# A change to a kernel

A Trainium2 kernel in Tile for eight cores. Each change is traced through the code before it is run; then its result is given, and at the end why.

## The inputs

From the reference program:

~~~python
D_MODEL = 1024
BATCH = 1
SEQ = 1024
DEPTH = 2
GRID_W = 64
CTX_LEN = 256
N_MIXERS = 2
EXPAND = 2
D_INNER = EXPAND * D_MODEL
MLSTM_HEADS = 4
MLSTM_HEAD_DIM = D_INNER // MLSTM_HEADS
QKV_BLOCK = 4
CONV_W = 3
CHUNK = 64
POOL_WINDOWS = (2, 4, 8, 16)
POOL_GROUPS = len(POOL_WINDOWS)
POOL_GROUP_DIM = D_INNER // POOL_GROUPS
N_LAYERS_A = (DEPTH + 1) // 2
N_LAYERS_B = DEPTH // 2
EPS = 1e-6
kernel_name = "hybrid_mlstm_pool_diffusion_block"
_drawn_inputs = setup_float32
def setup_float32(seed: int = 0) -> dict:
    key = jax.random.key(0)
    ks = jax.random.split(key, 32)
    nrm = lambda k, shape, s: jax.random.normal(k, shape, jnp.float32) * s
    d, e, h = D_MODEL, D_INNER, MLSTM_HEADS
    na, nb = N_LAYERS_A, N_LAYERS_B
    b_gate = lambda k: jnp.concatenate([
        nrm(k, (na, h), 0.1),
        jnp.broadcast_to(jnp.linspace(3.0, 6.0, h, dtype=jnp.float32), (na, h)) + nrm(jax.random.fold_in(k, 1), (na, h), 0.1)], axis=-1)
    return {
        "x": nrm(ks[0], (BATCH, SEQ, d), 1.0),
        "c": nrm(ks[1], (BATCH, d), 1.0),
        "ctx": nrm(ks[2], (BATCH, CTX_LEN, d), 1.0),
        "c_ctx": nrm(ks[3], (d,), 1.0),
        "w_ada": nrm(ks[4], (DEPTH, d, 3 * d), d ** -0.5),
        "b_ada": nrm(ks[5], (DEPTH, 3 * d), 0.02),
        "a_norm_pre": 1.0 + nrm(ks[6], (na, d), 0.02),
        "a_norm_post": 1.0 + nrm(ks[7], (na, d), 0.02),
        "a_w_in": nrm(ks[8], (na, d, 3 * e), d ** -0.5),
        "a_conv_w": nrm(ks[9], (na, CONV_W, e), CONV_W ** -0.5),
        "a_conv_b": nrm(ks[10], (na, e), 0.02),
        "a_w_q": nrm(ks[11], (na, e // QKV_BLOCK, QKV_BLOCK, QKV_BLOCK), QKV_BLOCK ** -0.5),
        "a_w_k": nrm(ks[12], (na, e // QKV_BLOCK, QKV_BLOCK, QKV_BLOCK), QKV_BLOCK ** -0.5),
        "a_w_v": nrm(ks[13], (na, e // QKV_BLOCK, QKV_BLOCK, QKV_BLOCK), QKV_BLOCK ** -0.5),
        "a_w_gate_f": nrm(ks[14], (na, 3 * e, 2 * h), 0.5 * (3 * e) ** -0.5),
        "a_b_gate_f": b_gate(ks[15]),
        "a_w_gate_b": nrm(ks[16], (na, 3 * e, 2 * h), 0.5 * (3 * e) ** -0.5),
        "a_b_gate_b": b_gate(ks[17]),
        "a_head_norm": 1.0 + nrm(ks[18], (na, e), 0.02),
        "a_skip": 1.0 + nrm(ks[19], (na, e), 0.02),
        "a_w_out": nrm(ks[20], (na, e, d), e ** -0.5),
        "b_norm_pre": 1.0 + nrm(ks[21], (nb, d), 0.02),
        "b_norm_post": 1.0 + nrm(ks[22], (nb, d), 0.02),
        "b_w_in": nrm(ks[23], (nb, d, 2 * e), d ** -0.5),
        "b_w_pool": nrm(ks[24], (nb, POOL_GROUPS, POOL_GROUP_DIM, POOL_GROUP_DIM), POOL_GROUP_DIM ** -0.5),
        "b_pool_scale": 1.0 + nrm(ks[25], (nb, e), 0.1),
        "b_w_out": nrm(ks[26], (nb, e, d), e ** -0.5),
    }
def setup_float32(seed=0):
    import zlib
    import numpy as np
    out = dict(_drawn_inputs(seed))
    spreads = {}
    factors = {'a_norm_pre': 2.684,
     'a_norm_post': 5.355,
     'a_conv_b': 3.785,
     'a_head_norm': 8.0,
     'a_skip': 6.648,
     'b_norm_pre': 4.129,
     'b_norm_post': 5.766}
    for name, (base, spread) in spreads.items():
        noise = np.random.default_rng([zlib.crc32(name.encode()), seed]).standard_normal(out[name].shape)
        drawn = base * np.exp(spread * noise) if base else spread * noise
        out[name] = jnp.asarray(drawn.astype(out[name].dtype))
    for name, factor in factors.items():
        out[name] = (out[name] * factor).astype(out[name].dtype)
    return out
def setup_inputs():
    return {k: jnp.asarray(v).astype(jnp.bfloat16) for k, v in setup_float32(0).items()}
~~~

## The kernel

This version passes the check below. Parts that the changes do not touch are left out, as marked.

~~~python
import numpy as np
import ml_dtypes
from concourse import mybir, bass
from concourse.libnrt import (
    TRN2_NUM_CORES_PER_NODE,
    PhysicalAddress,
    get_dma_mask_from_physical,
    logical_to_physical_core_id,
)
from concourse.kernels.custom_comms.operand import DstId, remote_transfer
FP = mybir.dt.float32
BF = mybir.dt.bfloat16
ACTF = mybir.ActivationFunctionType
ALU = mybir.AluOpType
GROUPS = [list(range(8))]
HD = ("core_a", "core_b")
ALL = ("core_a", "core_b", "hbm")
EPS = 1e-6
WINS = (2, 4, 8, 16)
RING = 16
def input_shard_spec():
    return {
        "w_ada": (None, None, ALL),
        "b_ada": (None, ALL),
        "a_conv_w": (None, None, HD),
        "a_conv_b": (None, HD),
        "a_w_q": (None, HD, None, None),
        "a_w_k": (None, HD, None, None),
        "a_w_v": (None, HD, None, None),
        "a_head_norm": (None, HD),
        "a_skip": (None, HD),
    }
def _box(n, w):
    idx = np.arange(n)
    lo = np.clip(idx - w // 2, 0, n)
    hi = np.clip(idx + w - w // 2, 0, n)
    a = np.zeros((n, n), np.float32)
    for i in range(n):
        a[i, lo[i]:hi[i]] = 1.0
    return a, (hi - lo).astype(np.float32)
def _token(r, i):
    return 64 * r + i if i < 64 else 1023 - (64 * r + (i - 64))
# ... lines 43 to 57 left out
def _consts():
    i = np.arange(128)
    ident = np.eye(128, dtype=np.float32)
    trix = (i[:, None] <= i[None, :]).astype(np.float32)
    triy = (i[:, None] >= i[None, :]).astype(np.float32)
    mkx = np.where(trix > 0, 0.0, -1e30).astype(np.float32)
    mky = np.where(triy > 0, 0.0, -1e30).astype(np.float32)
    ox = [0, 5, 1, 2, 3, 4]
    oy = [5, 0, 6, 7, 8, 9, 4, 3, 2, 1]
    om = np.zeros((128, 64), np.float32)
    cm = np.full((128, 64), -1e30, np.float32)
# ... lines 69 to 73 left out
    gm = (i[:, None] // 4 == np.arange(32)[None, :]).astype(np.float32)
    ones = np.ones((128, 128), np.float32)
    return np.concatenate([ident, trix, triy, mkx, mky, om, cm, gm, ones], axis=1)
def _perms():
    def half_rev(n):
        m = np.eye(n)
        m[n // 2:, n // 2:] = np.eye(n // 2)[::-1]
        return m
    p16 = np.zeros((128, 32))
    p16[:32] = half_rev(32)
    return np.concatenate([np.eye(128), half_rev(128), p16], axis=1)
def kernel(tc, ins, outs):
# ... lines 86 to 89 left out
    cst_d = nc.inline_tensor(_consts(), name="cst_tab")
    cstb_d = nc.inline_tensor(_perms().astype(bf), name="cstb_tab")
    pm_d = nc.inline_tensor(pm_np.astype(bf), name="pm_tab")
    inv_d = nc.inline_tensor(inv_np.astype(np.float32), name="inv_tab")
# ... lines 94 to 97 left out
    row_d = nc.dram_tensor("row_scr", [32, 128], BF)
    from contextlib import ExitStack
    with ExitStack() as st:
# ... lines 101 to 103 left out
        def T(shape, dt, name, tag=None, bufs=1):
            return sb.tile(shape, dt, name=name, tag=tag or name, bufs=bufs)
        def MM(name="mm", dt=FP, shape=(128, 512)):
            return pp.tile(list(shape), dt, name=name, tag="mm")
        def SM(shape, dt=FP, name="sm"):
            return ps.tile(list(shape), dt, name=name, tag="sm")
        def W4(name, shape=(128, 2048)):
            return sb.tile(list(shape), BF, name=name, tag="w4", bufs=RING)
        def F2(name, dt=FP, n=644):
            return sb.tile([128, n], dt, name=name, tag="f2k", bufs=3)
        def B1(name, shape=(128, 644)):
            return sb.tile(list(shape), BF, name=name, tag="b1k", bufs=6)
        v, a, g, t, s = nc.vector, nc.scalar, nc.gpsimd, nc.tensor, nc.sync
        mult, add, sub, amax, amin = ALU.mult, ALU.add, ALU.subtract, ALU.max, ALU.min
        ev = [0]
        def evac(o, i):
            ev[0] ^= 1
            if ev[0]:
                v.tensor_copy(o, i)
            else:
                a.copy(o, i)
        pid_s = s.partition_id()
        par_s = pid_s % 2
        h_s = pid_s // 2
# ... lines 128 to 130 left out
        wada = [[W4(f"wada{l}{j}", (128, 4, 384)) for j in range(2)] for l in range(2)]
        def load_ada(e, l):
            src = ins["w_ada"][l].rearrange("(p k) n -> p k n", k=8)
            for j in range(2):
                e.dma_start(out=wada[l][j][:], in_=src[:, 4 * j:4 * j + 4, :])
        load_ada(a, 0)
        vr1 = T([16, 128], BF, "vr1")
        g.dma_start(out=vr1[0:6, :], in_=ins["b_ada"][:, :].flatten().rearrange("(k p) -> k p", p=128))
        g.dma_start(out=vr1[6:14, :], in_=ins["a_norm_pre"][0].rearrange("(k p) -> k p", p=128))
        cstb = T([128, 288], BF, "cstb")
        g.dma_start(out=cstb[:], in_=cstb_d[:, :])
        identb, perm2, perm32 = cstb[:, 0:128], cstb[:, 128:256], cstb[0:32, 256:288]
        xs = T([128, 4, 1024], BF, "xs", tag="nMall")
# ... lines 144 to 149 left out
        win = [[W4(f"win{n}{j}", (128, 4, 512)) for j in range(2)] for n in range(3)]
        def load_win(n):
            for j in range(2):
                s.dma_start(out=win[n][j][:], in_=wsrc[:, 4 * j:4 * j + 4, bass.ds(h_s * 512 + n * 2048, 512)])
        load_win(0)
        wqkv = T([128, 3, 4, 4], BF, "wqkv")
        for n, nm in enumerate(("a_w_q", "a_w_k", "a_w_v")):
            g.dma_start(out=wqkv[:, n], in_=ins[nm][0].rearrange("(c g) i o -> (g i) c o", c=4))
        cst = T([128, 7 * 128 + 32], FP, "cst")
        g.dma_start(out=cst[:], in_=cst_d[:, :])
        identf = cst[:, 0:128]
        trix, triy = cst[:, 128:256], cst[:, 256:384]
        mkx, mky = cst[:, 384:512], cst[:, 512:640]
        om, cm = cst[:, 640:704], cst[:, 704:768]
        gmask = cst[:, 768:800]
        ones = cst[:, 800:928]
        vr2 = T([64, 128], BF, "vr2")
        vofs = {"bada": 0, "npreA": 6}
        at = 0
        for nm, src in (
            ("cw", ins["a_conv_w"][0].flatten()), ("cb", ins["a_conv_b"][0]),
            ("hn", ins["a_head_norm"][0]), ("sk", ins["a_skip"][0]),
            ("npreB", ins["b_norm_pre"][0]),
            ("npostA", ins["a_norm_post"][0]), ("npostB", ins["b_norm_post"][0]),
            ("psc", ins["b_pool_scale"][0]),
        ):
            n = src.shape[0] // 128
            g.dma_start(out=vr2[at:at + n, :], in_=src.rearrange("(k p) -> k p", p=128))
# ... lines 178 to 183 left out
        wg = T([128, 2, 3, 4, 8], BF, "wg")
        for d, nm in enumerate(("a_w_gate_f", "a_w_gate_b")):
            for n in range(3):
                s.dma_start(
                    out=wg[:, d, n],
                    in_=ins[nm][0][bass.ds(h_s * 512 + n * 2048, 512), :].rearrange("(c p) j -> p c j", p=128))
        bg = T([128, 2, 8], BF, "bg")
        for d, nm in enumerate(("a_b_gate_f", "a_b_gate_b")):
            s.dma_start(out=bg[:, d, :], in_=ins[nm][0].partition_broadcast(128))
        load_win(1)
        load_win(2)
        load_ada(s, 1)
        nhalf = T([128, 8], FP, "nhalf")
        v.memset(nhalf[:], -0.5)
        def rstd_of(dst, ss, scale, bias):
            tmp = T(list(ss.shape), FP, "rsq", bufs=4)
            v.tensor_scalar(tmp[:], ss, scale, bias, mult, add)
            g.tensor_tensor(dst, tmp[:], nhalf[0:ss.shape[0], 0:ss.shape[1]], ALU.pow)
# ... lines 202 to 218 left out
        v.tensor_copy(vec[:, 0:14], vps[:, 0:14])
        def VC(nm, k=0, n=1):
            return vec[:, vofs[nm] + k:vofs[nm] + k + n]
        def ada(l):
            aps = SM([128, 3, 2], FP, f"aps{l}")
            for i in range(3):
                for k in range(8):
                    t.matmul(aps[:, i, :], lhsT=wada[l][k // 4][:, k % 4, i * 128:(i + 1) * 128], rhs=sc2[:, :, k],
                             start=k == 0, stop=k == 7)
            asn = T([128, 2, 3], FP, f"asn{l}")
            v.scalar_tensor_tensor(
                asn[:], aps[:].rearrange("p i c -> p c i"), 0.5,
                VC("bada", 3 * l, 3).unsqueeze(1).to_broadcast([128, 2, 3]), mult, add)
            arv = T([128, 8, 6], FP, f"arv{l}")
            with tc.collective(replica_groups=GROUPS, shared_outs=[arv[:]], sems=1) as cl:
                (r,) = cl.sems
                inc = cl.remote_dma_broadcast_einops(
                    arv[:], asn[:].rearrange("p c i -> p (c i)"), remote_sem=r, repeat="R p f -> S p R f")
                cl.wait_inc(r, inc, acquire=[arv[:]])
            ac = T([128, 2, 24], FP, f"ac{l}")
            v.tensor_copy(ac[:].rearrange("p c (r i) -> p c r i", i=3),
                          arv[:].rearrange("p r (c i) -> p c r i", c=2))
            return ac
        ada0 = ada(0)
        modA = T([128, 2, 8], FP, "modA")
        for c2 in range(2):
            v.scalar_tensor_tensor(modA[:, c2], ada0[:, c2, 8:16], 1.0, VC("npreA", 0, 8), add, mult)
        hs = T([128, 2, 8, 328], BF, "hs", tag="PT")
        hTa = T([128, 2, 8, 4, 82], BF, "hTa", tag="X3")
        hT = [hTa[:, j] for j in range(2)]
# ... lines 249 to 251 left out
        for j in range(2):
# ... lines 253 to 269 left out
            v.tensor_copy(hs[:, j, 2:8].rearrange("p (h q) f -> p h (q f)", q=2),
                          hs[:, j, 0:2].rearrange("p q f -> p (q f)").unsqueeze(1).to_broadcast([128, 3, 656]))
            hj = hT[j].rearrange("p r k f -> p r (k f)")
            with tc.collective(replica_groups=GROUPS, shared_outs=[hj], sems=1) as cl:
                (r,) = cl.sems
                inc = cl.remote_dma_broadcast_einops(hj, hs[:, j], remote_sem=r, rearrange="R p S f -> S p R f")
                cl.wait_inc(r, inc, acquire=[hj])
        vps2 = SM([128, 64], BF, "vps2")
        t.transpose(vps2[:], vr2[:], identb[0:64, 0:64])
        v.tensor_copy(vec[:, 16:80], vps2[:])
        blk = T([128, 12, 128], BF, "blk")
        for n in range(3):
# ... lines 282 to 285 left out
            v.tensor_scalar(wsc[:], wqkv[:, n], sc, None, mult)
# ... lines 287 to 292 left out
        wgf = wg[:, 0].rearrange("p n c (ty h) -> p (n c) h ty", ty=2)
        wgb = wg[:, 1].rearrange("p n c (ty h) -> p (n c) h ty", ty=2)
        tmpg = T([128, 12, 4, 2], FP, "tmpg")
        for d in range(2):
            qf, qb = (P0, P1) if d == 0 else (P1, P0)
            for ty in range(2):
                v.tensor_scalar(tmpg[:, :, :, ty], wgf[:, :, :, ty], qf, None, mult)
                v.scalar_tensor_tensor(wgo[:, :, :, d, ty], wgb[:, :, :, ty], qb, tmpg[:, :, :, ty], mult, add)
        bgo = T([128, 4, 2, 2], FP, "bgo")
        tmpb = T([128, 4, 2], FP, "tmpb")
        b4 = T([128, 2, 8], FP, "b4")
        v.tensor_scalar(b4[:], bg[:], 0.25, None, mult)
        bgf = b4[:, 0].rearrange("p (ty h) -> p h ty", ty=2)
        bgb = b4[:, 1].rearrange("p (ty h) -> p h ty", ty=2)
        for d in range(2):
            qf, qb = (P0, P1) if d == 0 else (P1, P0)
            v.tensor_scalar(tmpb[:], bgf, qf, None, mult)
# ... lines 310 to 325 left out
        cw = T([128, 2, 4], FP, "cw")
# ... lines 327 to 343 left out
        xm = T([128, 4, 644], BF, "xm")
        xc = T([128, 4, 642], BF, "xc")
        g.memset(xm[:, :, 0:1], 0.0)
        g.memset(xm[:, :, 130:131], 0.0)
        def xmt(c, i):
            q = 1 if i == 0 else 131 + (i - 1) * 128
            return xm[:, c, q:q + 128]
        def xct(c, i):
            q = 0 if i == 0 else 130 + (i - 1) * 128
            return xc[:, c, q:q + 128]
        mps = [MM(f"xmp{c}") for c in range(4)]
        for kh in range(2):
            for c in range(4):
                for kk in range(4):
                    k = kh * 4 + kk
                    t.matmul(mps[c][:].rearrange("p (r t) -> p r t", r=8), lhsT=win[0][kh][:, kk, c * 128:(c + 1) * 128],
                             rhs=hT[kh][:, :, kk, 0:64], start=k == 0, stop=k == 7)
        for c in range(4):
# ... lines 362 to 372 left out
            g.tensor_scalar(c1[:, 0:n], xm[:, c, 1:1 + n], VC("cw", 4 + c), VC("cb", c), mult, add)
            v.scalar_tensor_tensor(c1[:, 0:n], xm[:, c, 0:n], cw[:, 0, c:c + 1], c1[:, 0:n], mult, add)
# ... lines 375 to 377 left out
        AB = T([128, 8, 512], BF, "AB", tag="AB")
        Aq, Bq = AB[:, 0:4], AB[:, 4:8]
        def zog(c):
            zp, op = MM("zp"), MM("op")
            for n, o in ((1, zp), (2, op)):
                for k in range(8):
                    t.matmul(o[:].rearrange("p (r t) -> p r t", r=8), lhsT=win[n][k // 4][:, k % 4, c * 128:(c + 1) * 128],
                             rhs=hT[k // 4][:, :, k % 4, 0:64], start=k == 0, stop=k == 7)
            tz = B1("tz", (128, 512))
            to = B1("to", (128, 512))
            sz = B1("sz", (128, 512))
            a.activation(tz[:], zp[:], ACTF.Tanh, scale=0.5)
            a.activation(to[:], op[:], ACTF.Tanh, scale=0.5)
            v.scalar_tensor_tensor(sz[:], tz[:], 1.0, zp[:], add, mult)
            v.scalar_tensor_tensor(tz[:], to[:], 1.0, sz[:], add, mult)
            v.tensor_scalar(Aq[:, c], tz[:], hnq[:, c:c + 1], None, mult)
            v.scalar_tensor_tensor(Bq[:, c], xc[:, c, 130:642], skq[:, c:c + 1], sz[:], mult, mult)
        zog(0)
        zog(1)
# ... lines 397 to 410 left out
        with tc.collective(replica_groups=GROUPS, shared_outs=[grv[:]], sems=1) as cl:
            (r,) = cl.sems
            inc = cl.remote_dma_broadcast_einops(
                grv[:], gsn[:].rearrange("p h q t j -> p (h q) (t j)"), remote_sem=r, rearrange="R p S f -> S p R f")
            cl.wait_inc(r, inc, acquire=[grv[:]])
        kvm = T([128, 5120], BF, "kvm", tag="X1")
        kvr = T([128, 5120], BF, "kvr")
        kT, vv = kvm[:, 0:2560].rearrange("p (c n) -> p c n", c=4), kvm[:, 2560:5120].rearrange("p (i n) -> p i n", i=5)
        kTr, vvr = kvr[:, 0:2560].rearrange("p (c n) -> p c n", c=4), kvr[:, 2560:5120].rearrange("p (i n) -> p i n", i=5)
        qT = T([128, 4, 512], BF, "qT")
        for c in range(4):
            mp, mc = MM("kp"), SM([128, 128], FP, "kpc")
            t.matmul(mp[:], lhsT=blk[:, 4 + c, :], rhs=xc[:, c, 130:642], start=True, stop=True)
            t.matmul(mc[:], lhsT=blk[:, 4 + c, :], rhs=xc[:, c, 0:128], start=True, stop=True)
            evac(kT[:, c, 128:640], mp[:])
            evac(kT[:, c, 0:128], mc[:])
        for i in range(5):
            mp = MM("vp")
            for c in range(4):
                t.matmul(mp[:, c * 128:(c + 1) * 128], lhsT=xmt(c, i), rhs=blk[:, 8 + c, :], start=True, stop=True)
            evac(vv[:, i, :], mp[:])
        with tc.collective(replica_groups=GROUPS, shared_outs=[kvr[:]], sems=2) as cl:
            arrived, passed = cl.sems
            pinc = cl.remote_sem_update_broadcast(passed).ins.remote_sem_inc()
            for arm in tc.SwitchCoreId([mybir.EngineType.Pool], n=TRN2_NUM_CORES_PER_NODE):
                lg = arm.logical - arm.logical % 8 + (arm.logical % 8 ^ 1)
                pd = logical_to_physical_core_id(lg % TRN2_NUM_CORES_PER_NODE, arm.node_id_4, trn_type="TRN2")
                pa = PhysicalAddress.from_phys(pd)
                mask = get_dma_mask_from_physical(arm.pa.phys, pd)
                cl.remote_dma_fused([remote_transfer(
                    dst_ids=[DstId(rid=pa.rid, pnc=pa.pnc)], dma_engine_mask=mask, remote_sem=arrived.sem,
                    src=kvm[:], dst=kvr[:])])
            cl.wait_inc(arrived, 16, acquire=[kvr[:]])
            cl.wait_inc(passed, pinc, acquire=[kvr[:]])
        for c in range(4):
            mp = MM("qp")
            t.matmul(mp[:], lhsT=blk[:, c, :], rhs=xc[:, c, 130:642], start=True, stop=True)
            evac(qT[:, c, :], mp[:])
        zog(2)
        zog(3)
        X = T([128, 2, 20], FP, "Xg")
        X2 = T([128, 2, 20], FP, "Xg2")
        gv = grv[:].rearrange("p (h q) f -> p h q f", q=2)
        v.tensor_tensor(X[:], gv[:, 0], gv[:, 1], add)
# ... lines 455 to 531 left out
        PT = T([128, 52, 128], BF, "PT")
        blocks = {}
        slot = [0]
        def take(n):
            o = slot[0]
            slot[0] += n
            return o
        def weigh(sp, i, d, j0, j1, diag):
            n = j1 - j0
            W = B1("W", (128, 4, 128))
            bias = ai[:, d, i:i + 1]
            if diag is None:
                a.activation(W[:, 0:n].rearrange("p a b -> p (a b)"), nM[d][:, j0 * 128:j1 * 128], ACTF.Exp, bias=bias)
            else:
                a.activation(W[:, diag - j0], nMd[d][:, diag], ACTF.Exp, bias=bias)
                lo, hi = (j0 + 1, j1) if diag == j0 else (j0, j1 - 1)
                if hi > lo:
                    a.activation(W[:, lo - j0:hi - j0].rearrange("p a b -> p (a b)"), nM[d][:, lo * 128:hi * 128],
                                 ACTF.Exp, bias=bias)
            o = take(n)
            v.tensor_tensor(PT[:, o:o + n].rearrange("p a b -> p (a b)"), sp[:, j0 * 128:j1 * 128],
                            W[:, 0:n].rearrange("p a b -> p (a b)"), mult)
            for j in range(j0, j1):
                blocks.setdefault((j, d), []).append((o + j - j0, i))
        for i in range(10):
            sp = MM("sp")
            kt, ii = (kT, i) if i < 5 else (kTr, i - 5)
            for c in range(4):
                t.matmul(sp[:], lhsT=kt[:, c, ii * 128:(ii + 1) * 128], rhs=qT[:, c, :], start=c == 0, stop=c == 3)
# ... lines 561 to 571 left out
        ada1 = ada(1)
        rc = T([128, 32], BF, "rc")
        v.tensor_tensor(rc[:, 0:8], ada0[:, 0, 16:24], VC("npostA", 0, 8), mult)
        v.scalar_tensor_tensor(rc[:, 8:16], ada1[:, 0, 8:16], 1.0, VC("npreB", 0, 8), add, mult)
        v.tensor_copy(rc[:, 16:24], ada1[:, 0, 0:8])
        v.tensor_tensor(rc[:, 24:32], ada1[:, 0, 16:24], VC("npostB", 0, 8), mult)
        rps = SM([32, 128], BF, "rps")
        t.transpose(rps[:], rc[:], identb)
        rr = T([32, 128], BF, "rr")
        v.tensor_copy(rr[:], rps[:])
        s.dma_start(out=row_d[:, :], in_=rr[:])
        rowb = T([128, 4, 1024], BF, "rowb")
        s.dma_start(out=rowb[:], in_=row_d[:, :].flatten().rearrange("(a n) -> a n", a=4).partition_broadcast(128))
        gpA, G1, SH1, gpB = (rowb[:, i, :] for i in range(4))
        wo_a = [W4(f"woa{j}", (128, 2, 1024)) for j in range(8)]
        wosrc = ins["a_w_out"][0].rearrange("(c p) n -> p c n", p=128)
        for j in range(8):
            s.dma_start(out=wo_a[j][:], in_=wosrc[:, j * 2:(j + 1) * 2, :])
        bsrc = ins["b_w_in"][0].rearrange("(k p) n -> p k n", p=128)
        wu = [W4(f"wu{k}") for k in range(8)]
        for k in range(8):
            s.dma_start(out=wu[k][:], in_=bsrc[:, k, 0:2048])
        Pm = T([128, 8, 1024], BF, "Pm", tag="X3")
        s.dma_start(out=Pm[:], in_=pm_d[bass.ds(pid_s, 1)].rearrange("o p (a b) -> (o p) a b", a=8))
        invc = T([128, 1024], FP, "invc", tag="xc")
        s.dma_start(out=invc[:], in_=inv_d[bass.ds(pid_s, 1)].rearrange("o n -> (o n)").partition_broadcast(128))
        ysn = T([128, 8, 4, 64], BF, "ysn")
        for j in range(4):
# ... lines 600 to 630 left out
            v.tensor_tensor(
                ysn[:, 2 * j:2 * j + 2].rearrange("p r c t -> p c r t"),
                ya[:].rearrange("p c (r t) -> p c r t", r=2),
                Bq[:, :, j * 128:(j + 1) * 128].rearrange("p c (r t) -> p c r t", r=2), add)
        def a2a(dst, src, pat="R p S f -> S p R f"):
            with tc.collective(replica_groups=GROUPS, shared_outs=[dst], sems=1) as cl:
                (r,) = cl.sems
                inc = cl.remote_dma_broadcast_einops(dst, src, remote_sem=r, rearrange=pat)
                cl.wait_inc(r, inc, acquire=[dst])
        yrv = T([128, 4, 8, 64], BF, "yrv")
        a2a(yrv[:], ysn[:], "R p S c t -> S p c R t")
        wz = [W4(f"wz{k}") for k in range(8)]
        for k in range(8):
            s.dma_start(out=wz[k][:], in_=bsrc[:, k, 2048:4096])
        wp = [W4(f"wp{k}", (128, 4, 512)) for k in range(4)]
        for k in range(4):
            s.dma_start(out=wp[k][:], in_=ins["b_w_pool"][0][k].rearrange("(c p) o -> p c o", p=128))
        wo_b = [T([128, 8, 1024], BF, f"wob{j}", tag=("X1" if j == 0 else "PT")) for j in range(2)]
        bosrc = ins["b_w_out"][0].rearrange("(c p) n -> p c n", p=128)
        for j in range(2):
            s.dma_start(out=wo_b[j][:], in_=bosrc[:, j * 8:(j + 1) * 8, :])
        ssA = T([128, 2], FP, "ssA")
        yps = [MM("yp0"), MM("yp1")]
        for kk in range(16):
            hh, c = kk // 4, kk % 4
            for n in range(2):
                t.matmul(yps[n][:], lhsT=yrv[:, c, 2 * hh:2 * hh + 2, :].rearrange("p q t -> p (q t)"),
                         rhs=wo_a[kk // 2][:, kk % 2, n * 512:(n + 1) * 512], start=kk == 0, stop=kk == 15)
        for n in range(2):
# ... lines 660 to 694 left out
        ur = T([128, 8, 256], BF, "ur", tag="yrv")
        a2a(ur[:], us[:])
        szb = T([128, 4, 4, 128], BF, "szb", tag="qT")
        def zB(gg):
            zp = MM("zpb")
            for o in range(4):
# ... lines 701 to 713 left out
        for ct_ in range(2):
            for half in range(2):
                hp = MM("hp")
                for rr_ in range(8):
                    t.matmul(hp[:], lhsT=ur[:, rr_, ct_ * 128:(ct_ + 1) * 128], rhs=Pm[:, rr_, half * 512:(half + 1) * 512],
                             start=rr_ == 0, stop=rr_ == 7)
                v.tensor_tensor(ds_[:, half * 4:half * 4 + 4, ct_, :], hp[:].rearrange("p (r t) -> p r t", r=4),
# ... lines 721 to 725 left out
        y2 = T([128, 4, 4, 128], BF, "y2", tag="ysn")
        for gg in range(4):
            wps = MM("wps")
            for o in range(4):
                for c in range(4):
                    t.matmul(wps[:, o * 128:(o + 1) * 128], lhsT=wp[gg][:, c, o * 128:(o + 1) * 128],
                             rhs=dr[:, 2 * gg + c // 2, c % 2, :], start=c == 0, stop=c == 3)
            v.tensor_tensor(y2[:, gg].rearrange("p a b -> p (a b)"), wps[:],
                            szb[:, gg].rearrange("p a b -> p (a b)"), mult)
        ssC = T([128, 2], FP, "ssC")
        yps = []
        for n in range(2):
            mp = MM("yp2")
            for kk in range(16):
                t.matmul(mp[:], lhsT=y2[:, kk // 4, kk % 4, :], rhs=wo_b[kk // 8][:, kk % 8, n * 512:(n + 1) * 512],
# ... lines 741 to 750 left out
        for n in range(2):
# ... lines 752 to 759 left out
            with tc.collective(replica_groups=GROUPS, shared_outs=[og[:]], sems=1) as cl:
                (r,) = cl.sems
                inc = cl.remote_dma_broadcast_einops(og[:], ob2[:, sl], remote_sem=r, repeat="R p f -> S p R f")
                cl.wait_inc(r, inc, acquire=[og[:]])
            s.dma_start(out=out[0][0:512, sl].rearrange("(r i) d -> i r d", i=64), in_=og[0:64])
            a.dma_start(out=out[0][512:1024, sl].rearrange("(r i) d -> i r d", i=64), in_=og[64:128, ::-1, :])
~~~

## The check

Each version is built for the chip and then run in the instruction-level simulator with its race detector on. The run must end, and the outputs must be finite and agree with the reference within bounds. A version can fail by a data race, a semaphore race, a deadlock, NaN or inf, wrong values, a read of memory that it has not written, or a refusal by the build. The simulator fills memory that was never written with NaN and refuses most reads of bytes that still belong to an earlier tile. Tile gives a tile its slot at its first write; tiles of one tag take their slots in the order in which the code first writes them, while other ready work may be reordered; a deadlock over slots is found when the kernel is built. The race detector takes semaphore waits and drains, with what follows from them, as order. Queue order serves between TensorE's matmuls and transposes, except in the row-tile case below; on another engine it does not order a compute instruction's write after an earlier compute instruction's read, whatever the distance. It also counts as data races, when nothing orders them, two engines on one PSUM bank and 32-partition quadrant, reads included; two matmuls from different row tiles of one tiling mode into one bank and quadrant; and two Pool instructions in which different Q7 cores both read or both write the same 16 partitions, the cores being counted from each operand's start partition. A wait on an engine's compute instruction covers its earlier compute instructions. Most reads of SBUF or PSUM bytes last written under another tensor's name are refused, padding included.

## Change 1, to the kernel above

~~~diff
--- before.py
+++ after.py
@@ -71,9 +71,8 @@
             for tj in o[a + 1:]:
                 om[base + ti, base + tj] = 1.0
                 cm[base + tj, base + ti] = 0.0
-    gm = (i[:, None] // 4 == np.arange(32)[None, :]).astype(np.float32)
     ones = np.ones((128, 128), np.float32)
-    return np.concatenate([ident, trix, triy, mkx, mky, om, cm, gm, ones], axis=1)
+    return np.concatenate([ident, trix, triy, mkx, mky, om, cm, ones], axis=1)
 def _perms():
     def half_rev(n):
         m = np.eye(n)
@@ -81,7 +80,8 @@
         return m
     p16 = np.zeros((128, 32))
     p16[:32] = half_rev(32)
-    return np.concatenate([np.eye(128), half_rev(128), p16], axis=1)
+    gm = (np.arange(128)[:, None] // 4 == np.arange(32)[None, :]).astype(np.float32)
+    return np.concatenate([np.eye(128), half_rev(128), p16, gm], axis=1)
 def kernel(tc, ins, outs):
     nc = tc.nc
     out = outs[0]
@@ -115,6 +115,10 @@
             return sb.tile(list(shape), BF, name=name, tag="b1k", bufs=6)
         v, a, g, t, s = nc.vector, nc.scalar, nc.gpsimd, nc.tensor, nc.sync
         mult, add, sub, amax, amin = ALU.mult, ALU.add, ALU.subtract, ALU.max, ALU.min
+        def after(dma, inst):
+            tc.add_manual_dep(dma.ins, inst.ins.name,
+                              mybir.DependencyInfo(mybir.DependencyClass.Sync, mybir.DependencyReason.DATA),
+                              reason="load window")
         ev = [0]
         def evac(o, i):
             ev[0] ^= 1
@@ -133,13 +137,18 @@
             src = ins["w_ada"][l].rearrange("(p k) n -> p k n", k=8)
             for j in range(2):
                 e.dma_start(out=wada[l][j][:], in_=src[:, 4 * j:4 * j + 4, :])
+        vr1 = T([16, 128], BF, "vr1")
         load_ada(a, 0)
-        vr1 = T([16, 128], BF, "vr1")
+        nhalf = T([128, 8], FP, "nhalf")
+        v.memset(nhalf[:], -0.5)
+        warm = T([128, 8], FP, "warm")
+        a.activation(warm[:], nhalf[:], ACTF.Tanh)
         g.dma_start(out=vr1[0:6, :], in_=ins["b_ada"][:, :].flatten().rearrange("(k p) -> k p", p=128))
         g.dma_start(out=vr1[6:14, :], in_=ins["a_norm_pre"][0].rearrange("(k p) -> k p", p=128))
-        cstb = T([128, 288], BF, "cstb")
+        cstb = T([128, 320], BF, "cstb")
         g.dma_start(out=cstb[:], in_=cstb_d[:, :])
         identb, perm2, perm32 = cstb[:, 0:128], cstb[:, 128:256], cstb[0:32, 256:288]
+        gmask = cstb[:, 288:320]
         xs = T([128, 4, 1024], BF, "xs", tag="nMall")
         xt, ct, xn, cn = xs[:, 0], xs[0:32, 1], xs[:, 2], xs[0:32, 3]
         s.dma_start(out=xt[0:64], in_=ins["x"][0][bass.ds(pid_s * 64, 64), :])
@@ -155,14 +164,12 @@
         wqkv = T([128, 3, 4, 4], BF, "wqkv")
         for n, nm in enumerate(("a_w_q", "a_w_k", "a_w_v")):
             g.dma_start(out=wqkv[:, n], in_=ins[nm][0].rearrange("(c g) i o -> (g i) c o", c=4))
-        cst = T([128, 7 * 128 + 32], FP, "cst")
-        g.dma_start(out=cst[:], in_=cst_d[:, :])
+        cst = T([128, 7 * 128], FP, "cst")
         identf = cst[:, 0:128]
         trix, triy = cst[:, 128:256], cst[:, 256:384]
         mkx, mky = cst[:, 384:512], cst[:, 512:640]
         om, cm = cst[:, 640:704], cst[:, 704:768]
-        gmask = cst[:, 768:800]
-        ones = cst[:, 800:928]
+        ones = cst[:, 768:896]
         vr2 = T([64, 128], BF, "vr2")
         vofs = {"bada": 0, "npreA": 6}
         at = 0
@@ -174,7 +181,7 @@
             ("psc", ins["b_pool_scale"][0]),
         ):
             n = src.shape[0] // 128
-            g.dma_start(out=vr2[at:at + n, :], in_=src.rearrange("(k p) -> k p", p=128))
+            s.dma_start(out=vr2[at:at + n, :], in_=src.rearrange("(k p) -> k p", p=128))
             vofs[nm] = 16 + at
             at += n
         assert at == 64
@@ -182,19 +189,19 @@
         s.dma_start(out=par[:], in_=par_d[bass.ds(par_s, 1)].rearrange("o p n -> (o p) n"))
         P1, P0 = par[:, 0:1], par[:, 1:2]
         wg = T([128, 2, 3, 4, 8], BF, "wg")
-        for d, nm in enumerate(("a_w_gate_f", "a_w_gate_b")):
-            for n in range(3):
-                s.dma_start(
-                    out=wg[:, d, n],
-                    in_=ins[nm][0][bass.ds(h_s * 512 + n * 2048, 512), :].rearrange("(c p) j -> p c j", p=128))
         bg = T([128, 2, 8], BF, "bg")
-        for d, nm in enumerate(("a_b_gate_f", "a_b_gate_b")):
-            s.dma_start(out=bg[:, d, :], in_=ins[nm][0].partition_broadcast(128))
-        load_win(1)
-        load_win(2)
-        load_ada(s, 1)
-        nhalf = T([128, 8], FP, "nhalf")
-        v.memset(nhalf[:], -0.5)
+        def loads_1(inst):
+            for d, nm in enumerate(("a_w_gate_f", "a_w_gate_b")):
+                for n in range(3):
+                    after(s.dma_start(
+                        out=wg[:, d, n],
+                        in_=ins[nm][0][bass.ds(h_s * 512 + n * 2048, 512), :].rearrange("(c p) j -> p c j", p=128)), inst)
+            for d, nm in enumerate(("a_b_gate_f", "a_b_gate_b")):
+                after(s.dma_start(out=bg[:, d, :], in_=ins[nm][0].partition_broadcast(128)), inst)
+            load_win(1)
+            load_win(2)
+            s.dma_start(out=cst[:], in_=cst_d[:, :])
+            load_ada(s, 1)
         def rstd_of(dst, ss, scale, bias):
             tmp = T(list(ss.shape), FP, "rsq", bufs=4)
             v.tensor_scalar(tmp[:], ss, scale, bias, mult, add)
@@ -267,8 +274,9 @@
                     a.activation(dst2, src2, ACTF.Identity, bias=ada0[:, 1, k:k + 1], scale=modA[:, 1, k:k + 1])
             for q in range(2):
                 v.tensor_copy(hv[:, q, :, 80:82], hv[:, 1 - q, :, 79:62:-16])
-            v.tensor_copy(hs[:, j, 2:8].rearrange("p (h q) f -> p h (q f)", q=2),
-                          hs[:, j, 0:2].rearrange("p q f -> p (q f)").unsqueeze(1).to_broadcast([128, 3, 656]))
+            v.tensor_copy(hs[:, j, 2:6].rearrange("p (h q) f -> p h (q f)", q=2),
+                          hs[:, j, 0:2].rearrange("p q f -> p (q f)").unsqueeze(1).to_broadcast([128, 2, 656]))
+            a.copy(hs[:, j, 6:8], hs[:, j, 0:2])
             hj = hT[j].rearrange("p r k f -> p r (k f)")
             with tc.collective(replica_groups=GROUPS, shared_outs=[hj], sems=1) as cl:
                 (r,) = cl.sems
@@ -283,7 +291,7 @@
             if n == 1:
                 sc = 0.5 * 512.0 ** -0.5
             wsc = T([128, 4, 4], FP, f"wsc{n}")
-            v.tensor_scalar(wsc[:], wqkv[:, n], sc, None, mult)
+            g.tensor_scalar(wsc[:], wqkv[:, n], sc, None, mult)
             for c in range(4):
                 g.tensor_tensor(
                     blk[:, n * 4 + c, :].rearrange("p (g o) -> p g o", o=4),
@@ -296,17 +304,17 @@
         for d in range(2):
             qf, qb = (P0, P1) if d == 0 else (P1, P0)
             for ty in range(2):
-                v.tensor_scalar(tmpg[:, :, :, ty], wgf[:, :, :, ty], qf, None, mult)
+                g.tensor_scalar(tmpg[:, :, :, ty], wgf[:, :, :, ty], qf, None, mult)
                 v.scalar_tensor_tensor(wgo[:, :, :, d, ty], wgb[:, :, :, ty], qb, tmpg[:, :, :, ty], mult, add)
         bgo = T([128, 4, 2, 2], FP, "bgo")
         tmpb = T([128, 4, 2], FP, "tmpb")
         b4 = T([128, 2, 8], FP, "b4")
-        v.tensor_scalar(b4[:], bg[:], 0.25, None, mult)
+        g.tensor_scalar(b4[:], bg[:], 0.25, None, mult)
         bgf = b4[:, 0].rearrange("p (ty h) -> p h ty", ty=2)
         bgb = b4[:, 1].rearrange("p (ty h) -> p h ty", ty=2)
         for d in range(2):
             qf, qb = (P0, P1) if d == 0 else (P1, P0)
-            v.tensor_scalar(tmpb[:], bgf, qf, None, mult)
+            g.tensor_scalar(tmpb[:], bgf, qf, None, mult)
             v.scalar_tensor_tensor(bgo[:, :, d, :], bgb, qb, tmpb[:], mult, add)
         blkT = T([128, 12, 128], BF, "blkT", tag="ysn")
         for n in range(3):
@@ -351,13 +359,23 @@
         def xct(c, i):
             q = 0 if i == 0 else 130 + (i - 1) * 128
             return xc[:, c, q:q + 128]
+        wo_a = [W4(f"woa{j}", (128, 2, 1024)) for j in range(8)]
+        wosrc = ins["a_w_out"][0].rearrange("(c p) n -> p c n", p=128)
+        def load_woa(j0, j1, inst=None):
+            for j in range(j0, j1):
+                d = s.dma_start(out=wo_a[j][:], in_=wosrc[:, j * 2:(j + 1) * 2, :])
+                if inst is not None:
+                    after(d, inst)
         mps = [MM(f"xmp{c}") for c in range(4)]
         for kh in range(2):
             for c in range(4):
                 for kk in range(4):
                     k = kh * 4 + kk
-                    t.matmul(mps[c][:].rearrange("p (r t) -> p r t", r=8), lhsT=win[0][kh][:, kk, c * 128:(c + 1) * 128],
+                    m_xm = t.matmul(mps[c][:].rearrange("p (r t) -> p r t", r=8), lhsT=win[0][kh][:, kk, c * 128:(c + 1) * 128],
                              rhs=hT[kh][:, :, kk, 0:64], start=k == 0, stop=k == 7)
+                    if kh == c == kk == 0:
+                        loads_1(m_xm)
+                        load_woa(0, 2)
         for c in range(4):
             mc = SM([128, 8, 18], FP, "mc")
             for k in range(8):
@@ -370,8 +388,14 @@
             c1 = F2("c1")
             c3 = B1("c3")
             th = B1("th")
-            g.tensor_scalar(c1[:, 0:n], xm[:, c, 1:1 + n], VC("cw", 4 + c), VC("cb", c), mult, add)
-            v.scalar_tensor_tensor(c1[:, 0:n], xm[:, c, 0:n], cw[:, 0, c:c + 1], c1[:, 0:n], mult, add)
+            if c % 2 == 0:
+                a.activation(c1[:, 0:n], xm[:, c, 1:1 + n], ACTF.Identity, bias=VC("cb", c), scale=VC("cw", 4 + c))
+                v.scalar_tensor_tensor(c1[:, 0:n], xm[:, c, 0:n], cw[:, 0, c:c + 1], c1[:, 0:n], mult, add)
+            else:
+                g.tensor_scalar(c1[:, 0:n], xm[:, c, 1:1 + n], VC("cw", 4 + c), VC("cb", c), mult, add)
+                c2 = F2("c2")
+                g.tensor_scalar(c2[:, 0:n], xm[:, c, 0:n], cw[:, 0, c:c + 1], None, mult)
+                g.tensor_tensor(c1[:, 0:n], c1[:, 0:n], c2[:, 0:n], add)
             v.scalar_tensor_tensor(c3[:, 0:n], xm[:, c, 2:2 + n], cw[:, 1, c:c + 1], c1[:, 0:n], mult, add)
             a.activation(th[:, 0:n], c3[:, 0:n], ACTF.Tanh, scale=0.5)
             v.scalar_tensor_tensor(xc[:, c, :], th[:, 0:n], 1.0, c3[:, 0:n], add, mult)
@@ -392,8 +416,6 @@
             v.scalar_tensor_tensor(tz[:], to[:], 1.0, sz[:], add, mult)
             v.tensor_scalar(Aq[:, c], tz[:], hnq[:, c:c + 1], None, mult)
             v.scalar_tensor_tensor(Bq[:, c], xc[:, c, 130:642], skq[:, c:c + 1], sz[:], mult, mult)
-        zog(0)
-        zog(1)
         gp_ps = SM([128, 5, 16], FP, "gp_ps")
         for i in range(5):
             for c in range(4):
@@ -413,45 +435,11 @@
             inc = cl.remote_dma_broadcast_einops(
                 grv[:], gsn[:].rearrange("p h q t j -> p (h q) (t j)"), remote_sem=r, rearrange="R p S f -> S p R f")
             cl.wait_inc(r, inc, acquire=[grv[:]])
-        kvm = T([128, 5120], BF, "kvm", tag="X1")
-        kvr = T([128, 5120], BF, "kvr")
-        kT, vv = kvm[:, 0:2560].rearrange("p (c n) -> p c n", c=4), kvm[:, 2560:5120].rearrange("p (i n) -> p i n", i=5)
-        kTr, vvr = kvr[:, 0:2560].rearrange("p (c n) -> p c n", c=4), kvr[:, 2560:5120].rearrange("p (i n) -> p i n", i=5)
-        qT = T([128, 4, 512], BF, "qT")
-        for c in range(4):
-            mp, mc = MM("kp"), SM([128, 128], FP, "kpc")
-            t.matmul(mp[:], lhsT=blk[:, 4 + c, :], rhs=xc[:, c, 130:642], start=True, stop=True)
-            t.matmul(mc[:], lhsT=blk[:, 4 + c, :], rhs=xc[:, c, 0:128], start=True, stop=True)
-            evac(kT[:, c, 128:640], mp[:])
-            evac(kT[:, c, 0:128], mc[:])
-        for i in range(5):
-            mp = MM("vp")
-            for c in range(4):
-                t.matmul(mp[:, c * 128:(c + 1) * 128], lhsT=xmt(c, i), rhs=blk[:, 8 + c, :], start=True, stop=True)
-            evac(vv[:, i, :], mp[:])
-        with tc.collective(replica_groups=GROUPS, shared_outs=[kvr[:]], sems=2) as cl:
-            arrived, passed = cl.sems
-            pinc = cl.remote_sem_update_broadcast(passed).ins.remote_sem_inc()
-            for arm in tc.SwitchCoreId([mybir.EngineType.Pool], n=TRN2_NUM_CORES_PER_NODE):
-                lg = arm.logical - arm.logical % 8 + (arm.logical % 8 ^ 1)
-                pd = logical_to_physical_core_id(lg % TRN2_NUM_CORES_PER_NODE, arm.node_id_4, trn_type="TRN2")
-                pa = PhysicalAddress.from_phys(pd)
-                mask = get_dma_mask_from_physical(arm.pa.phys, pd)
-                cl.remote_dma_fused([remote_transfer(
-                    dst_ids=[DstId(rid=pa.rid, pnc=pa.pnc)], dma_engine_mask=mask, remote_sem=arrived.sem,
-                    src=kvm[:], dst=kvr[:])])
-            cl.wait_inc(arrived, 16, acquire=[kvr[:]])
-            cl.wait_inc(passed, pinc, acquire=[kvr[:]])
-        for c in range(4):
-            mp = MM("qp")
-            t.matmul(mp[:], lhsT=blk[:, c, :], rhs=xc[:, c, 130:642], start=True, stop=True)
-            evac(qT[:, c, :], mp[:])
-        zog(2)
-        zog(3)
         X = T([128, 2, 20], FP, "Xg")
         X2 = T([128, 2, 20], FP, "Xg2")
         gv = grv[:].rearrange("p (h q) f -> p h q f", q=2)
-        v.tensor_tensor(X[:], gv[:, 0], gv[:, 1], add)
+        m_x = v.tensor_tensor(X[:], gv[:, 0], gv[:, 1], add)
+        load_woa(2, 8, m_x)
         v.tensor_tensor(X2[:], gv[:, 2], gv[:, 3], add)
         v.tensor_tensor(X[:], X[:], X2[:], add)
         pre = T([128, 2, 5, 2, 2], FP, "pre")
@@ -529,6 +517,64 @@
         flo = T([128, 64], FP, "flo")
         v.tensor_tensor(flo[:], mc_ps[:], bs[:].rearrange("p d t -> p (d t)"), add)
         a.activation(flo[:], flo[:], ACTF.Exp, scale=-1.0)
+        kvm = T([128, 5120], BF, "kvm", tag="X1")
+        kvr = T([128, 5120], BF, "kvr")
+        kT, vv = kvm[:, 0:2560].rearrange("p (c n) -> p c n", c=4), kvm[:, 2560:5120].rearrange("p (i n) -> p i n", i=5)
+        kTr, vvr = kvr[:, 0:2560].rearrange("p (c n) -> p c n", c=4), kvr[:, 2560:5120].rearrange("p (i n) -> p i n", i=5)
+        qT = T([128, 4, 512], BF, "qT")
+        for c in range(4):
+            mp, mc = MM("kp"), SM([128, 128], FP, "kpc")
+            t.matmul(mp[:], lhsT=blk[:, 4 + c, :], rhs=xc[:, c, 130:642], start=True, stop=True)
+            t.matmul(mc[:], lhsT=blk[:, 4 + c, :], rhs=xc[:, c, 0:128], start=True, stop=True)
+            evac(kT[:, c, 128:640], mp[:])
+            evac(kT[:, c, 0:128], mc[:])
+        for i in range(5):
+            mp = MM("vp")
+            for c in range(4):
+                t.matmul(mp[:, c * 128:(c + 1) * 128], lhsT=xmt(c, i), rhs=blk[:, 8 + c, :], start=True, stop=True)
+            evac(vv[:, i, :], mp[:])
+        with tc.collective(replica_groups=GROUPS, shared_outs=[kvr[:]], sems=2) as cl:
+            arrived, passed = cl.sems
+            pinc = cl.remote_sem_update_broadcast(passed).ins.remote_sem_inc()
+            for arm in tc.SwitchCoreId([mybir.EngineType.Pool], n=TRN2_NUM_CORES_PER_NODE):
+                lg = arm.logical - arm.logical % 8 + (arm.logical % 8 ^ 1)
+                pd = logical_to_physical_core_id(lg % TRN2_NUM_CORES_PER_NODE, arm.node_id_4, trn_type="TRN2")
+                pa = PhysicalAddress.from_phys(pd)
+                mask = get_dma_mask_from_physical(arm.pa.phys, pd)
+                cl.remote_dma_fused([remote_transfer(
+                    dst_ids=[DstId(rid=pa.rid, pnc=pa.pnc)], dma_engine_mask=mask, remote_sem=arrived.sem,
+                    src=kvm[:], dst=kvr[:])])
+            cl.wait_inc(arrived, 16, acquire=[kvr[:]])
+            cl.wait_inc(passed, pinc, acquire=[kvr[:]])
+        for c in range(4):
+            mp = MM("qp")
+            t.matmul(mp[:], lhsT=blk[:, c, :], rhs=xc[:, c, 130:642], start=True, stop=True)
+            evac(qT[:, c, :], mp[:])
+        for c in range(4):
+            zog(c)
+        ada1 = ada(1)
+        rc = T([128, 32], BF, "rc")
+        v.tensor_tensor(rc[:, 0:8], ada0[:, 0, 16:24], VC("npostA", 0, 8), mult)
+        v.scalar_tensor_tensor(rc[:, 8:16], ada1[:, 0, 8:16], 1.0, VC("npreB", 0, 8), add, mult)
+        v.tensor_copy(rc[:, 16:24], ada1[:, 0, 0:8])
+        v.tensor_tensor(rc[:, 24:32], ada1[:, 0, 16:24], VC("npostB", 0, 8), mult)
+        rps = SM([32, 128], BF, "rps")
+        t.transpose(rps[:], rc[:], identb)
+        rr = T([32, 128], BF, "rr")
+        v.tensor_copy(rr[:], rps[:])
+        s.dma_start(out=row_d[:, :], in_=rr[:])
+        rowb = T([128, 4, 1024], BF, "rowb")
+        s.dma_start(out=rowb[:], in_=row_d[:, :].flatten().rearrange("(a n) -> a n", a=4).partition_broadcast(128))
+        gpA, G1, SH1, gpB = (rowb[:, i, :] for i in range(4))
+        bsrc = ins["b_w_in"][0].rearrange("(k p) n -> p k n", p=128)
+        wu = [W4(f"wu{k}") for k in range(8)]
+        invc = T([128, 1024], FP, "invc", tag="xc")
+        Pm = T([128, 8, 1024], BF, "Pm", tag="X3")
+        def loads_2(inst):
+            for k in range(8):
+                after(s.dma_start(out=wu[k][:], in_=bsrc[:, k, 0:2048]), inst)
+            s.dma_start(out=Pm[:], in_=pm_d[bass.ds(pid_s, 1)].rearrange("o p (a b) -> (o p) a b", a=8))
+            s.dma_start(out=invc[:], in_=inv_d[bass.ds(pid_s, 1)].rearrange("o n -> (o n)").partition_broadcast(128))
         PT = T([128, 52, 128], BF, "PT")
         blocks = {}
         slot = [0]
@@ -557,7 +603,9 @@
             sp = MM("sp")
             kt, ii = (kT, i) if i < 5 else (kTr, i - 5)
             for c in range(4):
-                t.matmul(sp[:], lhsT=kt[:, c, ii * 128:(ii + 1) * 128], rhs=qT[:, c, :], start=c == 0, stop=c == 3)
+                m_s = t.matmul(sp[:], lhsT=kt[:, c, ii * 128:(ii + 1) * 128], rhs=qT[:, c, :], start=c == 0, stop=c == 3)
+            if i == 5:
+                loads_2(m_s)
             if i in (0, 5):
                 weigh(sp, i, 0, 0, 4, None)
                 weigh(sp, i, 1, 0, 4, None)
@@ -569,32 +617,6 @@
                 weigh(sp, i, 1, 0, jj + 1, jj)
         oneb = T([128, 1], BF, "oneb")
         v.memset(oneb[:], 1.0)
-        ada1 = ada(1)
-        rc = T([128, 32], BF, "rc")
-        v.tensor_tensor(rc[:, 0:8], ada0[:, 0, 16:24], VC("npostA", 0, 8), mult)
-        v.scalar_tensor_tensor(rc[:, 8:16], ada1[:, 0, 8:16], 1.0, VC("npreB", 0, 8), add, mult)
-        v.tensor_copy(rc[:, 16:24], ada1[:, 0, 0:8])
-        v.tensor_tensor(rc[:, 24:32], ada1[:, 0, 16:24], VC("npostB", 0, 8), mult)
-        rps = SM([32, 128], BF, "rps")
-        t.transpose(rps[:], rc[:], identb)
-        rr = T([32, 128], BF, "rr")
-        v.tensor_copy(rr[:], rps[:])
-        s.dma_start(out=row_d[:, :], in_=rr[:])
-        rowb = T([128, 4, 1024], BF, "rowb")
-        s.dma_start(out=rowb[:], in_=row_d[:, :].flatten().rearrange("(a n) -> a n", a=4).partition_broadcast(128))
-        gpA, G1, SH1, gpB = (rowb[:, i, :] for i in range(4))
-        wo_a = [W4(f"woa{j}", (128, 2, 1024)) for j in range(8)]
-        wosrc = ins["a_w_out"][0].rearrange("(c p) n -> p c n", p=128)
-        for j in range(8):
-            s.dma_start(out=wo_a[j][:], in_=wosrc[:, j * 2:(j + 1) * 2, :])
-        bsrc = ins["b_w_in"][0].rearrange("(k p) n -> p k n", p=128)
-        wu = [W4(f"wu{k}") for k in range(8)]
-        for k in range(8):
-            s.dma_start(out=wu[k][:], in_=bsrc[:, k, 0:2048])
-        Pm = T([128, 8, 1024], BF, "Pm", tag="X3")
-        s.dma_start(out=Pm[:], in_=pm_d[bass.ds(pid_s, 1)].rearrange("o p (a b) -> (o p) a b", a=8))
-        invc = T([128, 1024], FP, "invc", tag="xc")
-        s.dma_start(out=invc[:], in_=inv_d[bass.ds(pid_s, 1)].rearrange("o n -> (o n)").partition_broadcast(128))
         ysn = T([128, 8, 4, 64], BF, "ysn")
         for j in range(4):
             num, rec = [], []
@@ -639,24 +661,28 @@
                 cl.wait_inc(r, inc, acquire=[dst])
         yrv = T([128, 4, 8, 64], BF, "yrv")
         a2a(yrv[:], ysn[:], "R p S c t -> S p c R t")
-        wz = [W4(f"wz{k}") for k in range(8)]
-        for k in range(8):
-            s.dma_start(out=wz[k][:], in_=bsrc[:, k, 2048:4096])
+        wza = [T([128, 4, 2048], BF, f"wz{j}", tag=("X1" if j == 0 else "PT")) for j in range(2)]
+        wz = [wza[k // 4][:, k % 4] for k in range(8)]
         wp = [W4(f"wp{k}", (128, 4, 512)) for k in range(4)]
-        for k in range(4):
-            s.dma_start(out=wp[k][:], in_=ins["b_w_pool"][0][k].rearrange("(c p) o -> p c o", p=128))
-        wo_b = [T([128, 8, 1024], BF, f"wob{j}", tag=("X1" if j == 0 else "PT")) for j in range(2)]
+        wo_b = [W4(f"wob{j}", (128, 2, 1024)) for j in range(8)]
         bosrc = ins["b_w_out"][0].rearrange("(c p) n -> p c n", p=128)
-        for j in range(2):
-            s.dma_start(out=wo_b[j][:], in_=bosrc[:, j * 8:(j + 1) * 8, :])
+        def loads_3(inst):
+            for k in range(0, 8, 2):
+                after(s.dma_start(out=wza[k // 4][:, k % 4:k % 4 + 2], in_=bsrc[:, k:k + 2, 2048:4096]), inst)
+            for k in range(4):
+                s.dma_start(out=wp[k][:], in_=ins["b_w_pool"][0][k].rearrange("(c p) o -> p c o", p=128))
+        def load_wob(j0, j1, inst):
+            for j in range(j0, j1):
+                after(s.dma_start(out=wo_b[j][:], in_=bosrc[:, j * 2:(j + 1) * 2, :]), inst)
         ssA = T([128, 2], FP, "ssA")
         yps = [MM("yp0"), MM("yp1")]
-        for kk in range(16):
-            hh, c = kk // 4, kk % 4
-            for n in range(2):
-                t.matmul(yps[n][:], lhsT=yrv[:, c, 2 * hh:2 * hh + 2, :].rearrange("p q t -> p (q t)"),
+        for n in range(2):
+            for kk in range(16):
+                hh, c = kk // 4, kk % 4
+                m_o = t.matmul(yps[n][:], lhsT=yrv[:, c, 2 * hh:2 * hh + 2, :].rearrange("p q t -> p (q t)"),
                          rhs=wo_a[kk // 2][:, kk % 2, n * 512:(n + 1) * 512], start=kk == 0, stop=kk == 15)
-        for n in range(2):
+                if n == kk == 0:
+                    loads_3(m_o)
             junk = F2("junk", BF, 1024)
             a.activation(junk[:, 0:512], yps[n][:], ACTF.Square, accum_out=ssA[:, n:n + 1])
         ss = T([128, 1], FP, "ss", bufs=4)
@@ -715,8 +741,10 @@
             for half in range(2):
                 hp = MM("hp")
                 for rr_ in range(8):
-                    t.matmul(hp[:], lhsT=ur[:, rr_, ct_ * 128:(ct_ + 1) * 128], rhs=Pm[:, rr_, half * 512:(half + 1) * 512],
+                    m_p = t.matmul(hp[:], lhsT=ur[:, rr_, ct_ * 128:(ct_ + 1) * 128], rhs=Pm[:, rr_, half * 512:(half + 1) * 512],
                              start=rr_ == 0, stop=rr_ == 7)
+                if half == ct_ == 0:
+                    load_wob(0, 5, m_p)
                 v.tensor_tensor(ds_[:, half * 4:half * 4 + 4, ct_, :], hp[:].rearrange("p (r t) -> p r t", r=4),
                                 invc[:, half * 512:(half + 1) * 512].rearrange("p (r t) -> p r t", r=4), mult)
         dr = T([128, 8, 2, 128], BF, "dr", tag="kvr")
@@ -728,8 +756,10 @@
             wps = MM("wps")
             for o in range(4):
                 for c in range(4):
-                    t.matmul(wps[:, o * 128:(o + 1) * 128], lhsT=wp[gg][:, c, o * 128:(o + 1) * 128],
+                    m_w = t.matmul(wps[:, o * 128:(o + 1) * 128], lhsT=wp[gg][:, c, o * 128:(o + 1) * 128],
                              rhs=dr[:, 2 * gg + c // 2, c % 2, :], start=c == 0, stop=c == 3)
+            if gg == 0:
+                load_wob(5, 8, m_w)
             v.tensor_tensor(y2[:, gg].rearrange("p a b -> p (a b)"), wps[:],
                             szb[:, gg].rearrange("p a b -> p (a b)"), mult)
         ssC = T([128, 2], FP, "ssC")
@@ -737,7 +767,7 @@
         for n in range(2):
             mp = MM("yp2")
             for kk in range(16):
-                t.matmul(mp[:], lhsT=y2[:, kk // 4, kk % 4, :], rhs=wo_b[kk // 8][:, kk % 8, n * 512:(n + 1) * 512],
+                t.matmul(mp[:], lhsT=y2[:, kk // 4, kk % 4, :], rhs=wo_b[kk // 2][:, kk % 2, n * 512:(n + 1) * 512],
                          start=kk == 0, stop=kk == 15)
             junk = F2("junk", BF, 1024)
             a.activation(junk[:, 0:512], mp[:], ACTF.Square, accum_out=ssC[:, n:n + 1])
~~~

### Trace

1. The diff, in its order.
 - `_consts` loses `gm` and `_perms` gains it: `cst` goes to 896 columns, `cstb` to 320.
 - `after` adds a Sync dependency from an instruction to a DMA.
 - `vr1`, `nhalf` move up and `warm` is new. `gmask` becomes `cstb[:, 288:320]`, `ones` becomes `cst[:, 768:896]`.
 - The `vr2` loads go from Pool to SP. The loads of `wg`, `bg`, `win[1]`, `win[2]`, `cst` and `wada[1]` go into `loads_1(inst)`.
 - The copy into `hs` is split between VectorE and ScalarE. `wsc`, one `tmpg` product, `b4` and `tmpb` go to Pool.
 - `load_woa` is new; `loads_1(m_xm)` and `load_woa(0, 2)` run in the xm matmul loop.
 - The convolution alternates engines and adds `c2` (tag f2k).
 - The k/v/q block, its exchange, all `zog` calls, `ada1` and the row broadcast go after `flo`. `wu`, `Pm` and `invc` load in `loads_2`.
 - `wz` moves to tags X1 and PT, `wo_b` to the w4 ring; `loads_3` and `load_wob` are new; the `yps` loop becomes n-outer.

2. Constants. Removing `gm` from the concatenation gives 7 blocks: 5 of 128, then 64 + 64, then 128, which is 896 = `7 * 128`. `ones` begins at 640 + 64 + 64 = 768 and ends at 896. `_perms` gives 128 + 128 + 32 + 32 = 320. The mask holds only 0 and 1, exact in bf16. The column ranges agree with the tiles.

3. The split copy into `hs`. VectorE fills indices 2:6 in two repeats of the pair 0:2, and ScalarE fills 6:8 from 0:2. Indices 2 to 7 are covered once each, with the old even/odd pattern. Disjoint SBUF writes with both sources written beforehand: this closes.

4. New Pool operands. `wqkv`, `wg`, `bg`, `par`, `xm`, `cw`, `c1` and `c2` are all SBUF tiles, so the PSUM exclusion stated in the Trainium skill's page on PSUM is not touched. All start at partition 0 and span 128 partitions, so each Q7 core stays on its own 16 partitions. In the odd convolution trips `c1` + `c2` equals the old fused product, and two live f2k tiles fit 3 slots.

5. The w4 ring, 16 slots, in order of first write: `wada[0]` 1-2, `win[0]` 3-4, `win[1]` 5-6, `win[2]` 7-8, `wada[1]` 9-10, `woa` 11-18, `wu` 19-26, `wp` 27-30, `wo_b` 31-38. `woa6` and `woa7` (17, 18) need the slots of `wada[0]`, finished with `ada(0)`. `wu0` to `wu7` need 3-10, last read by the xm, `zog` and `ada(1)` matmuls, all earlier in the code than `loads_2`. `wp` needs `woa0` to `woa3`, whose last reads are in the n = 1 trip; those matmuls do not depend on `wp`. `wo_b` 31-34 need `woa4` to `woa7`, and 35-38 need `wu0` to `wu3`, read before the pooling. No slot cycle appears here.

6. Tags reused by moved loads. `Pm` (X3) follows `hTa`, whose last readers are the `zog` matmuls, now ahead of `loads_2`. `invc` (xc) follows `xc`, last read in `zog`. `wza` on X1 and PT follows `kvm` and `PT`, both consumed in the `ysn` loop before `loads_3`; each half is 4 * 2048 * 2 = 16384 bytes, the size `wo_b` had there. The collectives keep one order: gates, k/v exchange, `ada1`.

7. Now each tile whose load moved into a function, and its first read. The function body executes at the call. The only call of `loads_1` is in the xm loop, under `if kh == c == kk == 0`, after `m_xm`, which follows the declarations of `xm` and `xc`. `win[1]`, `win[2]` are first read in `zog` and `wada[1]` in `ada(1)`, both later. For `cst`, the printed readers do not settle a reader ahead of the loop, since several stretches are left out.

8. Are `wg` and `bg` read only after that call? The lines `wgf = wg[:, 0].rearrange(...)` and `wgb = wg[:, 1].rearrange(...)` stand after the `blk` construction and before `blkT`, `cw`, `xm`, `xc` and the xm loop. Directly beneath them, at kernel-body level and not in a function, run
 `g.tensor_scalar(tmpg[:, :, :, ty], wgf[:, :, :, ty], qf, None, mult)` and
 `v.scalar_tensor_tensor(wgo[...], wgb[:, :, :, ty], qb, tmpg[...], mult, add)`.
 First trip, d = 0, ty = 0: Pool reads `wg[:, 0]`, 12 x 4 values per partition. Writers of `wg` before that point: the old six `s.dma_start` calls sat above `rstd_of`, but the diff removes them there. None is left. The last trip, d = 1, ty = 1, meets the same state.

9. `bg` follows the same course. `g.tensor_scalar(b4[:], bg[:], 0.25, None, mult)` precedes the xm loop, and the two DMAs into `bg` are issued only in `loads_1`.

10. Could the scheduler place the DMAs ahead of the reads? Dependencies come from access history in code order. At the Pool read the history of `wg` is empty, so no wait on the load is generated. The later DMA becomes a write after that read, and it also carries `after(..., inst)` on the first xm matmul. Reordering cannot turn that into a load before the read. Moreover `wg` and `bg` are single-slot tiles under their own tags and receive a slot only at the first write, so at the read no valid bytes exist under those names.

11. Consequence. `tmpg`, `wgo`, `b4` and `bgo` are built from storage nobody has written, and the gate weights of every core derive from them. The read itself comes before any arithmetic effect, so it is met ahead of NaN downstream. Whether the builder or the simulator reports it depends on how a slotless read is treated, which the printed lines do not show; in either case the fault is a read before the first write.

12. Weighing. The ring order, tag reuse, constants and engine moves close on the printed lines. The reads of `wg` and `bg` ahead of `loads_1(m_xm)` occur on every schedule and every core. The forecast is a failure by reading never-written memory, with a build refusal or a slot deadlock from the same cause as the lesser alternatives.

Verdict before the run: it reads memory that it has not written, or goes out of bounds (chance of passing: 4 in 100).

### Result

The version read memory that it had not written, or went out of bounds.

~~~text
concourse.bass_interp.WorkerFailure: Worker process crashed during simulation: 1 (exit code 1), 2 (exit code 1), 3 (exit code 1), 4 (exit code 1), 5 (exit code 1), 6 (exit code 1), 7 (exit code 1), 8 (exit code 1)
Worker 1 raised RuntimeError: Attempt to read data for sbuf tensor bg_153 (id: 27) accessed memory that's uninitialized
(The other workers' errors are in this exception's `raised`, and on stderr.)
~~~

## Trying a fix

Steps 8 and 9 found it: the message's `bg_153`, reported by Worker 1, is the `bg` that `b4` reads before `loads_1(m_xm)` writes it. `wg` has the same fault. Both loads must precede their readers in code, so they return to their declarations.

~~~diff
--- before.py
+++ after.py
@@ -191,12 +191,12 @@
         wg = T([128, 2, 3, 4, 8], BF, "wg")
         bg = T([128, 2, 8], BF, "bg")
-        def loads_1(inst):
-            for d, nm in enumerate(("a_w_gate_f", "a_w_gate_b")):
-                for n in range(3):
-                    after(s.dma_start(
-                        out=wg[:, d, n],
-                        in_=ins[nm][0][bass.ds(h_s * 512 + n * 2048, 512), :].rearrange("(c p) j -> p c j", p=128)), inst)
-            for d, nm in enumerate(("a_b_gate_f", "a_b_gate_b")):
-                after(s.dma_start(out=bg[:, d, :], in_=ins[nm][0].partition_broadcast(128)), inst)
+        for d, nm in enumerate(("a_w_gate_f", "a_w_gate_b")):
+            for n in range(3):
+                s.dma_start(
+                    out=wg[:, d, n],
+                    in_=ins[nm][0][bass.ds(h_s * 512 + n * 2048, 512), :].rearrange("(c p) j -> p c j", p=128))
+        for d, nm in enumerate(("a_b_gate_f", "a_b_gate_b")):
+            s.dma_start(out=bg[:, d, :], in_=ins[nm][0].partition_broadcast(128))
+        def loads_1():
             load_win(1)
             load_win(2)
@@ -375,5 +375,5 @@
                              rhs=hT[kh][:, :, kk, 0:64], start=k == 0, stop=k == 7)
                     if kh == c == kk == 0:
-                        loads_1(m_xm)
+                        loads_1()
                         load_woa(0, 2)
         for c in range(4):
~~~

Eight DMAs now write all of `wg` and `bg` before `tmpg`, `wgo` and `b4` read them, so those reads wait for data. No tile or w4 slot changes, and the remaining loads keep their place in the xm loop. `loads_1` loses its gate on `m_xm`, which only those DMAs carried. The remaining risk is `cst`, still loaded in `loads_1`: a left-out reader ahead of the loop would fail the same way. Moving the mask to `cstb` makes that unlikely. Chance of passing: 77 in 100.

The patched version passed the check.

The run confirms that issuing the eight DMAs into `wg` and `bg` ahead of their readers ends the failure; the patched version was not run on a chip. The patch cures the fault. It gives up the `m_xm` window for these loads. The other loads of `loads_1` stay in the xm loop, but they carry no dependency on `m_xm` of their own, so what remains there is only their place in the code. The pass also settles the forecast's open risk: `cst` has no reader ahead of that loop that the check refuses. No further place needs mending.

## Why change 1 failed

Tile takes dependencies from accesses in the order in which the code makes them, so a load must stand in the code before the first read of its tile. The result bears this out: the DMAs into `bg` stood later in the code, and the read did not wait for them. Before the change, the loads above `rstd_of` stood ahead of every printed reader. A chip would be harmed (not run): the gate weights and biases would be computed from whatever bytes lay there.

The trace in hindsight. The forecast was right. Steps 8 and 9 decided it, and step 10 rightly excludes rescue by reordering.

Step 7 left open whether a left-out stretch reads `cst` ahead of the loop. The patched version still loads `cst` in the xm loop and passes, so no such reader made the check fail.

Step 11 left open whether the builder or the simulator would object. The result settles it: the simulator did.

To carry over. When loads are moved into a function called from a later loop, find the first read of every tile it fills and check that the call stands above that read in the code.
